# A change to a kernel

A Trainium2 kernel in raw Bass. Each change is traced through the code before it is run; then its result is given, and at the end why.

## The inputs

From the reference program:

~~~python
D_MODEL = 1024
BATCH = 1
SEQ = 1024
DEPTH = 1
DEC_BATCH = 8
DEC_SEQ = 1
PAST_LEN = 8192
PAGE_SIZE = 128
HGRN_HEADS = 8
HGRN_DK = 128
HGRN_F = HGRN_HEADS * HGRN_DK
HGRN_DV = D_MODEL // HGRN_HEADS
HGRN_V = HGRN_HEADS * HGRN_DV
HGRN_CHUNK = 64
LRU_WIDTH = D_MODEL
LRU_BLOCKS = 8
LRU_BW = LRU_WIDTH // LRU_BLOCKS
LRU_C = 8.0
CONV_W = 4
D_FF = 2816
EPS = 1e-6
IN_SPLITS = (HGRN_F, HGRN_F, HGRN_V, HGRN_V, LRU_WIDTH, LRU_WIDTH, D_MODEL, D_MODEL)
IN_WIDTH = HGRN_F * 2 + HGRN_V * 2 + LRU_WIDTH * 2 + D_MODEL * 2
kernel_name = "hgrn2_rglru_gated_macaron_step"
_drawn_inputs = setup_inputs
def setup_inputs(seed: int = 0) -> dict:
    key = jax.random.key(seed)
    ks = jax.random.split(key, 32)
    f32 = jnp.float32
    nrm = lambda k, shape, s: (jax.random.normal(k, shape, f32) * s)
    gain = lambda k, shape: 1.0 + 0.05 * jax.random.normal(k, shape, f32)
    u = jax.random.uniform(ks[20], (DEPTH, LRU_WIDTH), f32, 0.9, 0.999)
    sl = u ** (1.0 / LRU_C)
    lam = jnp.log(sl) - jnp.log1p(-sl)
    return {
        "x_prompt": nrm(ks[0], (BATCH, SEQ, D_MODEL), 1.0),
        "x_sample": nrm(ks[1], (DEC_BATCH, DEC_SEQ, D_MODEL), 1.0),
        "state_hgrn": nrm(ks[2], (DEPTH, DEC_BATCH, HGRN_HEADS, HGRN_DK, HGRN_DV), 0.5),
        "state_lru": nrm(ks[3], (DEPTH, DEC_BATCH, LRU_WIDTH), 0.5),
        "state_conv": nrm(ks[4], (DEPTH, DEC_BATCH, CONV_W - 1, LRU_WIDTH), 1.0),
        "ffn1_norm": gain(ks[5], (DEPTH, D_MODEL)),
        "ffn1_w_gate": nrm(ks[6], (DEPTH, D_MODEL, D_FF), D_MODEL ** -0.5),
        "ffn1_w_up": nrm(ks[7], (DEPTH, D_MODEL, D_FF), D_MODEL ** -0.5),
        "ffn1_w_down": nrm(ks[8], (DEPTH, D_FF, D_MODEL), D_FF ** -0.5),
        "mix_norm": gain(ks[9], (DEPTH, D_MODEL)),
        "w_in": nrm(ks[10], (DEPTH, D_MODEL, IN_WIDTH), D_MODEL ** -0.5),
        "hgrn_lower_bounds": nrm(ks[11], (DEPTH + 1, HGRN_F), 0.1),
        "hgrn_out_norm": gain(ks[12], (DEPTH, HGRN_V)),
        "conv_w": nrm(ks[13], (DEPTH, CONV_W, LRU_WIDTH), CONV_W ** -0.5),
        "conv_b": nrm(ks[14], (DEPTH, LRU_WIDTH), 0.01),
        "lru_w_a": nrm(ks[15], (DEPTH, LRU_BLOCKS, LRU_BW, LRU_BW), LRU_BW ** -0.5),
        "lru_b_a": nrm(ks[16], (DEPTH, LRU_WIDTH), 0.01),
        "lru_w_x": nrm(ks[17], (DEPTH, LRU_BLOCKS, LRU_BW, LRU_BW), LRU_BW ** -0.5),
        "lru_b_x": nrm(ks[18], (DEPTH, LRU_WIDTH), 0.01),
        "lru_lambda": lam,
        "w_a_up": nrm(ks[21], (DEPTH, HGRN_V, D_MODEL), HGRN_V ** -0.5),
        "w_b_up": nrm(ks[22], (DEPTH, LRU_WIDTH, D_MODEL), LRU_WIDTH ** -0.5),
        "w_out": nrm(ks[23], (DEPTH, D_MODEL, D_MODEL), D_MODEL ** -0.5),
        "ffn2_norm": gain(ks[24], (DEPTH, D_MODEL)),
        "ffn2_w_gate": nrm(ks[25], (DEPTH, D_MODEL, D_FF), D_MODEL ** -0.5),
        "ffn2_w_up": nrm(ks[26], (DEPTH, D_MODEL, D_FF), D_MODEL ** -0.5),
        "ffn2_w_down": nrm(ks[27], (DEPTH, D_FF, D_MODEL), D_FF ** -0.5),
        "final_norm": gain(ks[28], (D_MODEL,)),
    }
def setup_inputs(seed=0):
    import zlib
    import numpy as np
    out = dict(_drawn_inputs(seed))
    spreads = {}
    factors = {'hgrn_out_norm': 3.738, 'lru_b_a': 22.194, 'lru_b_x': 8.0, 'ffn2_norm': 3.013}
    for name, (base, spread) in spreads.items():
        noise = np.random.default_rng([zlib.crc32(name.encode()), seed]).standard_normal(out[name].shape)
        drawn = base * np.exp(spread * noise) if base else spread * noise
        out[name] = __import__('jax').numpy.asarray(drawn.astype(out[name].dtype))
    for name, factor in factors.items():
        out[name] = (out[name] * factor).astype(out[name].dtype)
    return out
~~~

## The kernel

This version passes the check below. Parts that the changes do not touch are left out, as marked.

~~~python
from contextlib import ExitStack
import concourse.bass as bass
from concourse import mybir
ALU = mybir.AluOpType
ACT = mybir.ActivationFunctionType
F32 = mybir.dt.float32
F32R = mybir.dt.float32r
BF16 = mybir.dt.bfloat16
U8 = mybir.dt.uint8
P = 128
D = 1024
KT = D // P
SEQ = 1024
DEC = 8
T = SEQ + DEC
NT = 3
TG = T // NT
# ... lines 18 to 47 left out
def tg(t):
    return slice(t * TG, (t + 1) * TG)
def wait(eng, sem, value):
    if not (isinstance(value, int) and value <= 0):
        eng.wait_ge(sem, value)
# ... lines 53 to 64 left out
def split_hi(act, k, slab, slot):
    act.wait_ge(k.slab_loaded[slab.buf], slab.pair * 16 + 16)
    act.activation(k.w_hi[slot][:, :], k.raw[slab.buf][:, :], ACT.Copy).then_inc(k.slab_hi, 1)
def split_lo(dve, k, slab, slot):
    dve.wait_ge(k.slab_hi, slab.done)
    dve.tensor_tensor(k.w_lo[slot][:, :], k.raw[slab.buf][:, :], k.w_hi[slot][:, :].bitcast(F32),
                      ALU.subtract).then_inc(k.slab_ready, 1)
# ... lines 72 to 83 left out
def norm_square(act, k, s, t, m):
    n = KT * t + m
    s.x_ready(act, t, m)
    if n >= 4:
        if (n - 4) % KT == KT - 1:
            act.wait_ge(s.mean_ready, (n - 4) // KT + 1)
        else:
            act.wait_ge(s.added, 6 * ((n - 4) // KT) + max((n - 4) % KT, 1))
    act.activation(s.square[n % 4][:, :], s.x[:, m, tg(t)], ACT.Square).then_inc(s.squared, 1)
def norm_rstd(act, k, s, t):
    act.wait_ge(s.mean_ready, t + 1)
    act.activation(s.rstd[:, tg(t)], k.bank[s.bank][:, 0:TG], ACT.Ln, bias=k.eps[:, 0:1]).then_inc(s.rstd_step, 1)
    act.wait_ge(s.rstd_step, 2 * t + 1)
    act.activation(s.rstd[:, tg(t)], s.rstd[:, tg(t)], ACT.Exp, scale=-0.5).then_inc(s.rstd_step, 1)
# ... lines 98 to 107 left out
def norm_add(eng, k, s, t, m):
    eng.wait_ge(s.squared, KT * t + m + 1)
    if m > 1:
        eng.wait_ge(s.added, 6 * t + m - 1)
    before = s.square[0] if m == 1 else s.sumsq[t % 2]
    eng.tensor_tensor(s.sumsq[t % 2][:, :], before[:, :], s.square[m % 4][:, :], ALU.add).then_inc(s.added, 1)
def norm_gpsimd(pool, k, s):
    for t in range(NT):
        wait(pool, s.mean_ready, t - 1)
        for m in range(1, KT - 1):
            norm_add(pool, k, s, t, m)
def norm_mean(pe, k, s, t):
    out = k.bank[s.bank][:, 0:TG]
    wait(pe, s.rstd_step, 2 * t - 1)
    pe.wait_ge(s.added, 6 * (t + 1))
    pe.matmul(out, k.ones_d[:, :], s.sumsq[t % 2][:, :], start=True, stop=False)
    pe.wait_ge(s.squared, KT * (t + 1))
    pe.matmul(out, k.ones_d[:, :], s.square[(KT - 1) % 4][:, :], start=False, stop=True).then_inc(s.mean_ready, 1)
def norm_apply(dve, k, s, t, m):
    if m == 0:
        dve.wait_ge(s.rstd_step, 2 * t + 2)
    dve.scalar_tensor_tensor(k.y[:, m, tg(t)], s.x[:, m, tg(t)], k.vec[:, s.gain, m:m + 1],
                             s.rstd[:, tg(t)], ALU.mult, ALU.mult).then_inc(s.h_ready, 1)
# ... lines 131 to 174 left out
def head_square_scalar(act, k, n1, n):
# ... lines 176 to 179 left out
    act.activation(n1.square[n % KT][:, :], n1.x[:, m, half(h)], ACT.Square).then_inc(n1.squared, 1)
# ... lines 181 to 185 left out
def head_mean(pe, k, n1, h):
    wait(pe, n1.rstd_step, 2 * h - 1)
    for n in range(KT * h, KT * h + KT):
        if n < KT and n % 2:
            pe.wait_ge(n1.squared_vector, n // 2 + 1)
        else:
            pe.wait_ge(n1.squared, n // 2 + 1 if n < KT else n - KT // 2 + 1)
# ... lines 193 to 203 left out
def block_part(part):
    return (slice(0, HW), slice(0, TG), slice(TG, HW))[part]
# ... lines 206 to 210 left out
    m, here, at = 2 * kappa + e, block_part(part), token_part(h, part)
# ... lines 212 to 218 left out
def head_high(act, k, s, j, kappa, part=ALL):
# ... lines 220 to 229 left out
    act.activation(s.blk_hi[j][:, kappa, here], src[:, kappa, here], ACT.Copy)\
        .then_inc(s.norm.early_hi if part == EARLY else s.norm.block_hi, 1)
def head_low(dve, k, s, j, kappa, part=ALL):
# ... lines 233 to 235 left out
    low = dve.tensor_tensor(s.blk_lo[j][:, kappa, here], src[:, kappa, here], s.blk_hi[j][:, kappa, here].bitcast(F32),
                            ALU.subtract)
# ... lines 238 to 246 left out
def head_tees(dve, k, s, kappa):
# ... lines 248 to 250 left out
    dve.tensor_tensor(t1[:, kappa, :], t3[:, kappa, :], t1[:, kappa, :], ALU.subtract).then_inc(n.tees, 1)
    dve.tensor_tensor(t3[:, kappa, :], t3[:, kappa, :], t2[:, kappa, :], ALU.subtract).then_inc(n.tees, 1)
    dve.wait_ge(n.tees, 4 * kappa + 2)
    dve.tensor_tensor(t2[:, kappa, :], t2[:, kappa, :], t1[:, kappa, :], ALU.subtract).then_inc(n.tees, 1)
    dve.wait_ge(n.tees, 4 * kappa + 3)
    dve.tensor_tensor(t4[:, kappa, :], t4[:, kappa, :], t2[:, kappa, :], ALU.subtract).then_inc(n.tees, 1)
def ffn_tensor(pe, k, s):
# ... lines 258 to 314 left out
    def down(i, last=False):
# ... lines 316 to 318 left out
        for t in range(NT):
            pe.wait_ge(s.hidden_lo, i * 4 + (3 if t == 0 else 4))
            for m in range(KT):
                n = 8 * t + m
                wait(pe, s.down_used, i * 24 + (n - 3))
                if first and n in (0, 2):
                    pe.wait_ge(s.silu if n == 0 else s.hidden, 4)
                for f in range(2):
                    done = three(pe, k.bank[DOWN_BANKS[n % 4]][:, 0:TG], ffn_weight(s, base + 2 * (m // 4) + f, m % 4),
                                 (s.hid_hi[:, f, tg(t)], s.hid_lo[:, f, tg(t)]), f == 0, f == 1)
# ... lines 329 to 345 left out
def unit_high(act, k, s, i, u):
# ... lines 347 to 371 left out
    act.activation(s.u_hi[u % 6][:, :], src, ACT.Copy).then_inc(s.unit_hi, 1)
def unit_low(dve, k, s, i, u):
# ... lines 374 to 389 left out
    dve.tensor_tensor(s.u_lo[u % 6][:, :], src, s.u_hi[u % 6][:, :].bitcast(F32), ALU.subtract).then_inc(s.unit_lo, 1)
def unit_sums(dve, k, s, i, n, places):
    s1, s3, s2, s4 = (t[:, :] for t in s.sum)
    (a11, a12), (a21, a22) = ([r[:, columns(b)] for b in range(2)] for r in k.raw)
    for place in places:
# ... lines 395 to 397 left out
        elif place == 1:
            slab_here(dve, k, s, i, 2 * n)
            out, a, b, op = s3, a21, a11, ALU.subtract
        elif place == 2:
            dve.wait_ge(s.sums, eights(i, 4 * n + 1))
            out, a, b, op = s2, s1, a11, ALU.subtract
        else:
            dve.wait_ge(s.sums, eights(i, 4 * n + 3))
            out, a, b, op = s4, a12, s2, ALU.subtract
# ... lines 407 to 411 left out
def hidden_high(act, k, s, i, n):
    f, h = hidden_part(i, n)
    act.wait_ge(s.hidden, i * 4 + (n + 1))
    act.activation(s.hid_hi[:, f, half(h)], s.gt[:, f, half(h)], ACT.Copy).then_inc(s.hidden_hi, 1)
def hidden_low(dve, k, s, i, n):
    f, h = hidden_part(i, n)
    dve.wait_ge(s.hidden_hi, i * 4 + (n + 1))
    dve.tensor_tensor(s.hid_lo[:, f, half(h)], s.gt[:, f, half(h)], s.hid_hi[:, f, half(h)].bitcast(F32),
                      ALU.subtract).then_inc(s.hidden_lo, 1)
def ffn_scalar(act, k, s):
# ... lines 422 to 451 left out
    def snap(i, up, n):
# ... lines 453 to 456 left out
        act.activation(halves(s.snap_t[n][:, :]), both(k, pair), ACT.Copy).then_inc(s.snap, 1)
# ... lines 458 to 506 left out
def ffn_vector(dve, k, s):
# ... lines 508 to 539 left out
        at = (0, 2, 1)[n]
# ... lines 541 to 556 left out
    def add(i, t, m):
        dve.wait_ge(s.down_ready, i * 24 + (8 * t + m + 1))
        dve.scalar_tensor_tensor(s.x[:, m, tg(t)], k.bank[DOWN_BANKS[(8 * t + m) % 4]][:, 0:TG], 0.5, s.x[:, m, tg(t)],
# ... lines 560 to 692 left out
def pair_high(act, k, s, j, c, p, first=False):
# ... lines 694 to 698 left out
    act.activation(s.u_hi[p][:, :], pair_source(k, s, p), ACT.Copy).then_inc(s.unit_hi, 1)
def pair_low(dve, k, s, j, c, p):
    dve.wait_ge(s.unit_hi, seven(j, c, p + 1))
    dve.tensor_tensor(s.u_lo[p][:, :], pair_source(k, s, p), s.u_hi[p][:, :].bitcast(F32), ALU.subtract)\
        .then_inc(s.unit_lo, 1)
def pair_sums(dve, k, s, j, c, places):
    s1, s3, s2, s4 = (t[:, :] for t in s.sum)
    (a11, a12), (a21, a22) = ([r[:, columns(b)] for b in range(2)] for r in k.raw)
    for place in places:
# ... lines 708 to 710 left out
        elif place == 1:
            row_slab(dve, k, j, c, 0)
            out, a, b, op = s3, a21, a11, ALU.subtract
        elif place == 2:
            dve.wait_ge(s.sums, four_of(j, c, 1))
            out, a, b, op = s2, s1, a11, ALU.subtract
        else:
            dve.wait_ge(s.sums, four_of(j, c, 3))
            out, a, b, op = s4, a12, s2, ALU.subtract
        dve.tensor_tensor(out, a, b, op).then_inc(s.sums, 1)
def snap(act, k, s, j, c, n):
    act.wait_ge(s.prod, seven(j, c, (1, 3, 4)[n]))
    act.activation(halves(s.snap_t[n][:, :]), both(k, (c, c, 1 - c)[n]), ACT.Copy).then_inc(s.snap, 1)
def mix(dve, k, s, j, c, n, to):
    at = (0, 2, 1)[n]
# ... lines 726 to 729 left out
def pair_tensor(pe, k, s, j, c, after, first=False):
# ... lines 731 to 762 left out
def plain_high(act, k, s, u):
    row = (u // 2) % 2
    row_slab(act, k, 0, u // 4, row)
    act.activation(s.u_hi[u][:, :], k.raw[row][:, columns(u % 2)], ACT.Copy).then_inc(s.unit_hi, 1)
def plain_low(dve, k, s, u):
    dve.wait_ge(s.unit_hi, u + 1)
    dve.tensor_tensor(s.u_lo[u][:, :], k.raw[(u // 2) % 2][:, columns(u % 2)], s.u_hi[u][:, :].bitcast(F32),
                      ALU.subtract).then_inc(s.unit_lo, 1)
# ... lines 771 to 826 left out
def plain_scalar(act, k, s):
    n = s.norm
    def read(n):
        tile, h = (0, 1, 3, 2, 0, 1, 2, 3)[n], n // 4
        to = (s.f, s.q, s.vb, s.sg)[tile]
        function = (ACT.Sigmoid, ACT.Silu, ACT.Copy, ACT.Silu)[tile]
# ... lines 833 to 864 left out
    for n in range(14):
        add(n)
        if n in (1, 2, 3, 4, 8, 9, 11, 12):
            plain_low(dve, k, s, (1, 2, 3, 4, 8, 9, 11, 12).index(n))
    for step in range(8):
        j, kappa = (B11, B21)[step // 4], step % 4
        head_fresh(dve, k, s, j, kappa, EARLY)
        if step < 5:
            add(14 + 2 * step)
        if kappa:
            head_low(dve, k, s, j, kappa - 1, EARLY)
        if step < 5:
            add(15 + 2 * step)
        if kappa == KAPPAS - 1:
            head_low(dve, k, s, j, kappa, EARLY)
def plain_vector(dve, k, s):
    def lows(j):
        for kappa in range(KAPPAS):
            head_low(dve, k, s, j, kappa)
    for j in (B11, B21):
        for kappa in range(KAPPAS + 1):
            if kappa < KAPPAS:
                head_fresh(dve, k, s, j, kappa, LATE)
            if kappa:
                head_low(dve, k, s, j, kappa - 1, LATE)
    for kappa in range(KAPPAS + 1):
        if kappa < KAPPAS:
            for j in (B12, B22):
                head_fresh(dve, k, s, j, kappa)
        if kappa:
            for j in (B12, B22):
# ... lines 896 to 901 stand in the diff
    for kappa in range(KAPPAS):
        head_tees(dve, k, s, kappa)
    affine(dve, k, s, 0, first=True)
    pair_sums(dve, k, s, 1, 0, range(4))
    for p in (0, 1):
        pair_low(dve, k, s, 1, 0, p)
    cumulate(dve, k, s, 0)
    lows(T2)
    keys(dve, k, s, 0)
    lows(T3)
    queries(dve, k, s, 0, first=True)
    for p in (2, 3):
        pair_low(dve, k, s, 1, 0, p)
    lows(T1)
def log_decay(act, k, s, j):
    act.wait_ge(s.f_ready, j * 1 + 1)
    act.activation(s.b[:, :], s.f[:, 0:SEQ], ACT.Ln).then_inc(s.logf, 1)
def exp_decay(act, k, s, j):
    act.wait_ge(s.cum, j * 1 + 1)
    act.activation(s.ke[:, 0:SEQ], s.b[:, :], ACT.Exp, scale=-1.0).then_inc(s.exp_minus, 1)
    act.activation(s.b[:, :], s.b[:, :], ACT.Exp).then_inc(s.exp_plus, 1)
def affine(dve, k, s, j, first=False):
    if first:
        dve.wait_ge(s.first_used, 5)
    else:
        dve.wait_ge(s.shaped, j * 5 - 3)
    dve.tensor_scalar(s.f[:, :], s.f[:, :], k.par[:, 1, bass.ds(j, 1)], k.par[:, 0, bass.ds(j, 1)],
                      ALU.mult, ALU.add).then_inc(s.f_ready, 1)
def cumulate(dve, k, s, j):
    dve.wait_ge(s.f_ready, j * 1 + 1)
    dve.tensor_copy(s.el[:, 16:24], s.f[:, SEQ:T]).then_inc(s.el_ready, 1)
    dve.wait_ge(s.logf, j * 1 + 1)
    dve.tensor_tensor_scan(s.b[:, :], k.reset[:, :], s.b[:, :], 0.0, ALU.mult, ALU.add).then_inc(s.cum, 1)
def keys(dve, k, s, j):
# ... lines 936 to 941 stand in the diff
def queries(dve, k, s, j, first=False):
    dve.wait_ge(s.exp_plus, j * 1 + 1)
    dve.tensor_copy(s.el[:, 0:16], s.b[:, CHUNK - 1:SEQ:CHUNK]).then_inc(s.el_ready, 1)
    if first:
        dve.wait_ge(s.first_used, 6)
    else:
        dve.wait_ge(s.shaped, j * 5 - 2)
        dve.wait_ge(s.taken, one_of(j, 0))
        dve.wait_ge(s.gated, j * 1)
    dve.tensor_copy(s.qe[:, SEQ:T], s.q[:, SEQ:T]).then_inc(s.qe_s, 1)
    dve.wait_ge(s.el_ready, j * 2 + 2)
    dve.wait_ge(s.qe_s, j * 1 + 1)
    dve.tensor_tensor(s.qe[:, 0:SEQ], s.q[:, 0:SEQ], s.b[:, :], ALU.mult).then_inc(s.qe_ready, 1)
def core_tensor(pe, k, s, h, n):
    def chunk_keys(n):
        tok = slice(n * P, (n + 1) * P)
        wait(pe, s.kt_used, h * 9 + n)
        pe.transpose(k.bank[4][:, 0:P], s.ke[:, tok], k.ident[:, :]).then_inc(s.kt_ready, 1)
        wait(pe, s.sc_used, h * 8 + n)
        pe.matmul(k.bank[5][:, 0:P], s.ke[:, tok], s.qe[:, tok], start=True, stop=True).then_inc(s.sc_ready, 1)
    def updates(n):
        pe.wait_ge(s.kt_used, h * 9 + (n + 1))
        wait(pe, s.u_used, h * 16 + 2 * n)
        for c in range(2):
            pe.matmul(k.bank[6][:, c * P:(c + 1) * P], s.kt[n % 2][:, c, :], s.v[:, n, :], start=True, stop=True)\
                .then_inc(s.u_ready, 1)
    def output(n):
        pe.wait_ge(s.state, h * 17 + (2 * n + 2))
        pe.wait_ge(s.sc_used, h * 8 + (n + 1))
        wait(pe, s.o_used, h * 9 + n)
        o = k.bank[7]
        for c in range(2):
            cols = slice(n * P + c * CHUNK, n * P + (c + 1) * CHUNK)
            pe.matmul(o[:, c * CHUNK:(c + 1) * CHUNK], s.s[(2 * n + c) % 4][:, :], s.qe[:, cols],
                      start=c == 0, stop=False, skip_group_check=True)
        pe.matmul(o[:, 0:P], s.v[:, n, :], s.sc[n % 2][:, :], start=False, stop=True, skip_group_check=True)\
            .then_inc(s.o_ready, 1)
    if n == 1:
        pe.wait_ge(s.v_ready, h * 3 + 3)
    if 1 <= n < 9:
        updates(n - 1)
    if 2 <= n < 10:
        output(n - 2)
    if n == 0:
        pe.wait_ge(s.ke_ready, h * 1 + 1)
        pe.wait_ge(s.qe_ready, h * 1 + 1)
        pe.wait_ge(s.v_ready, h * 3 + 1)
    if n < 8:
        chunk_keys(n)
    if n == 8:
        pe.wait_ge(s.kt_used, h * 9 + 8)
        pe.transpose(k.bank[4][0:DEC, 0:P], s.ke[:, SEQ:T], k.ident[:, :]).then_inc(s.kt_ready, 1)
    if n in (9, 10):
        q = n - 9
        pe.wait_ge(s.kt_used, h * 9 + 9)
        pe.wait_ge(s.vm_ready, h * 2 + (q + 1))
        pe.wait_ge(s.u_used, h * 16 + 16)
        pe.wait_ge(s.sc_used, h * 8 + 8)
        pe.matmul(k.bank[6 - q][:, 0:4 * P], s.kt[0][0:DEC, 0, :], s.vm[0:DEC, :, :], start=True, stop=True)\
            .then_inc(s.u_ready, 1)
    if n == 11:
        pe.wait_ge(s.ss_new, h * 8 + 8)
        pe.wait_ge(s.o_used, h * 9 + 8)
        for b in range(DEC):
            last = pe.matmul(k.bank[7][:, b:b + 1], s.ss[:, b, :], s.qe[:, SEQ + b:SEQ + b + 1], start=True, stop=True)
# ... lines 1007 to 1017 stand in the diff
    else:
        pe.wait_ge(s.taken, one_of(j, -1))
        pe.wait_ge(s.mixed, three_of(j, -1, 1))
        pe.wait_ge(s.ln, j * 3 - 3)
    pe.transpose(k.bank[5][0:DEC, 0:P], s.vb[:, SEQ:T], k.ident[:, :]).then_inc(s.vt_ready, 1)
    for n in range(TILES):
        last = pe.transpose(k.bank[6 + n // 4][:, (n % 4) * P:(n % 4 + 1) * P], s.vb[:, n * P:(n + 1) * P],
                            k.ident[:, :])
        if n % 4 == 3:
            last.then_inc(s.vt_ready, 1)
def core_scalar(act, k, s, h, n):
    if 1 <= n < 9:
        m = n - 1
        act.wait_ge(s.u_ready, h * 18 + (2 * m + 2))
        for c in range(2):
            if m >= 2:
                act.wait_ge(s.state, h * 17 + (2 * m - 1))
            act.activation(s.ue[m % 2][:, c, :], k.bank[6][:, c * P:(c + 1) * P], ACT.Identity,
                           scale=s.el[:, 2 * m + c:2 * m + c + 1]).then_inc(s.u_used, 1)
    if n < 9:
        act.wait_ge(s.kt_ready, h * 9 + (n + 1))
        if n >= 2:
            act.wait_ge(s.u_ready, h * 18 + 2 * (n - 1))
        if n < 8:
            act.activation(s.kt[n % 2][0:CHUNK, 0, :], k.bank[4][0:CHUNK, 0:P], ACT.Copy)
            act.activation(s.kt[n % 2][CHUNK:P, 1, :], k.bank[4][CHUNK:P, 0:P], ACT.Copy).then_inc(s.kt_used, 1)
        else:
            act.activation(s.kt[0][0:DEC, 0, :], k.bank[4][0:DEC, 0:P], ACT.Copy).then_inc(s.kt_used, 1)
def core_turned(act, k, s, h):
    for n in range(3):
        act.wait_ge(s.vt_ready, h * 3 + (n + 1))
        first, tiles, rows = ((TILES, 1, DEC), (0, 4, P), (4, 4, P))[n]
        act.activation(s.v[0:rows, first:first + tiles, :].rearrange("p a d -> p (a d)"),
                       k.bank[5 + n][0:rows, 0:tiles * P], ACT.Copy).then_inc(s.v_ready, 1)
def core_vector(dve, k, s, h, n):
# ... lines 1053 to 1058 left out
    if 1 <= n < 9:
        for c in (2 * (n - 1), 2 * (n - 1) + 1):
            dve.wait_ge(s.u_used, h * 16 + (c + 1))
            dve.wait_ge(s.state, h * 17 + (c + 1))
            dve.scalar_tensor_tensor(s.s[(c + 1) % 4][:, :], s.s[c % 4][:, :], s.el[:, c:c + 1],
                                     s.ue[(n - 1) % 2][:, c % 2, :], ALU.mult, ALU.add).then_inc(s.state, 1)
    if n < 8:
        wait_apart(dve, s.sc_ready, h * 8 + (n + 1), s.dve_passed)
        dve.copy_predicated(s.sc[n % 2][:, :], k.mask[:, :], k.bank[5][:, 0:P]).then_inc(s.sc_used, 1)
    if n in (8, 9):
        q = n - 8
        if q:
            dve.wait_ge(s.u_ready, h * 18 + 17)
        dve.tensor_tensor(s.vm[0:DEC, :, :], s.v[0:DEC, 8:9, :].to_broadcast((DEC, 4, P)),
                          k.ident[0:DEC, 4 * q:4 * q + 4].unsqueeze(2).to_broadcast((DEC, 4, P)),
                          ALU.mult).then_inc(s.vm_ready, 1)
    if n in (9, 10):
        q = n - 9
        dve.wait_ge(s.u_ready, h * 18 + (17 + q))
        dve.wait_ge(s.ss_loaded, h * 16 + 16)
        for b in range(4 * q, 4 * q + 4):
            dve.scalar_tensor_tensor(s.ss[:, b, :], s.ss[:, b, :], s.el[:, 16 + b:17 + b],
                                     k.bank[6 - q][:, (b % 4) * P:(b % 4 + 1) * P],
                                     ALU.mult, ALU.add).then_inc(s.ss_new, 1)
    if n == 11:
        dve.wait_ge(s.o_ready, h * 9 + 9)
        dve.tensor_copy(s.qe[:, SEQ:T], k.bank[7][:, 0:DEC]).then_inc(s.o_used, 1)
        wait(dve, s.pstate_stored, h * 16)
        dve.wait_ge(s.state, h * 17 + 17)
        dve.tensor_copy(s.s_out[:, :], s.s[0][:, :]).then_inc(s.pstate_ready, 1)
def finish_square(act, k, s, h):
    act.wait_ge(s.o_used, h * 9 + 9)
# ... lines 1091 to 1096 stand in the diff
        act.activation(s.sq[:, tg(t)], k.bank[MEAN_BANKS[t]][:, 0:TG], ACT.Ln, bias=k.eps[:, 0:1]).then_inc(s.ln, 1)
def finish_rstd(act, k, s, h):
    act.wait_ge(s.ln, h * 3 + 3)
    act.activation(s.sq[:, :], s.sq[:, :], ACT.Exp, scale=-0.5).then_inc(s.rstd, 1)
def finish_vector(dve, k, s, h, first=False):
    o = s.qe[:, :]
    dve.wait_ge(s.rstd, h * 1 + 1)
    dve.scalar_tensor_tensor(o, o, k.vec[:, GO, bass.ds(h, 1)], s.sq[:, :], ALU.mult, ALU.mult).then_inc(s.scaled, 1)
    dve.wait_ge(s.scaled, h * 1 + 1)
    if first:
        dve.wait_ge(s.first_used, 8)
    else:
        dve.wait_ge(s.shaped, h * 5)
    dve.tensor_tensor(s.sq[:, :], o, s.sg[:, :], ALU.mult).then_inc(s.gated, 1)
def store_states(sp, k, s, h):
    sp.wait_ge(s.ss_new, h * 8 + 8)
    sp.wait_ge(s.o_ready, h * 9 + 9)
    sp.dma_start(k.hgrn_s[bass.ds(h, 1)].rearrange("a p c -> p (a c)"),
                 s.ss[:, :, :].rearrange("p b d -> p (b d)")).then_inc(s.ss_stored, 16)
    sp.wait_ge(s.pstate_ready, h * 1 + 1)
    sp.dma_start(k.hgrn_p[bass.ds(h, 1)].rearrange("a p c -> p (a c)"), s.s_out[:, :]).then_inc(s.pstate_stored, 16)
def load_states(sp, k, s, h):
    wait(sp, s.ss_stored, h * 16)
    sp.dma_start(s.ss[:, :, :].rearrange("p b d -> p (b d)"),
                 k.state_hgrn[bass.ds(h, 1)].rearrange("a p c -> p (a c)")).then_inc(s.ss_loaded, 16)
def store_out(sp, k, s, h):
    sp.wait_ge(s.gated, h * 1 + 1)
    sp.dma_start(k.oa_dram[bass.ds(h, 1)].rearrange("a p t -> p (a t)"), s.sq[:, :]).then_inc(s.o_stored, 16)
def store_gates(sp, k, s, j):
    sp.wait_ge(s.gate_shaped, j * 3 - 21)
    sp.wait_ge(s.taken, one_of(j, 0))
    sp.dma_start(k.sg_dram[bass.ds(j * 2 - 16, 2)].rearrange("a p t -> p a t"), s.sgt[:, :, :])\
# ... lines 1129 to 1132 left out
def lru_tensor(pe, k, s, b, t):
# ... lines 1134 to 1136 left out
    wait(pe, s.gates_used, b * 6 + (2 if t == 2 else 0))
    for c in range(2):
        pe.matmul(k.bank[4 + 2 * c + t % 2][:, 0:TG], s.lw[:, c, :], s.xc[:, tg(t)],
                  start=True, stop=True).then_inc(s.gates_ready, 1)
def lru_gpsimd(pool, k, s):
    def block(b):
        wait(pool, s.gates_ready, b * 6)
# ... lines 1144 to 1149 left out
def lru_gates(act, k, s, b, t):
    for c, (dst, bias) in enumerate(((s.rb, BA), (s.ib, BX))):
        wait_apart(act, s.gates_ready, b * 6 + (2 * t + c + 1), s.act_passed)
        act.activation(dst[:, tg(t)], k.bank[4 + 2 * c + t % 2][:, 0:TG], ACT.Sigmoid,
# ... lines 1154 to 1157 left out
def lru_power(act, k, s, b):
# ... lines 1159 to 1163 left out
    wait(act, s.z_stored, b * 16)
# ... lines 1165 to 1168 left out
def lru_conv(dve, k, s, j, rounds):
# ... lines 1170 to 1174 left out
    for n in rounds:
        if n == 0:
            dve.wait_ge(s.mixed, three_of(j, 0, 0))
            wait(dve, s.gated_in, b * 1)
# ... lines 1179 to 1204 left out
    dve.tensor_tensor(s.ib[:, :], s.ib[:, :], s.tb[:, :], ALU.mult).then_inc(s.driven, 1)
    dve.wait_ge(s.driven, b * 1 + 1)
    dve.tensor_tensor_scan(s.tb[:, 0:SEQ], s.rb[:, 0:SEQ], s.ib[:, 0:SEQ], 0.0, ALU.mult, ALU.add).then_inc(s.states, 1)
    dve.tensor_tensor(s.tb[:, SEQ:T], s.rb[:, SEQ:T], k.h0[:, one, :].rearrange("p a b -> p (a b)"), ALU.mult)\
        .then_inc(s.states, 1)
    dve.wait_ge(s.states, b * 5 + 2)
    dve.tensor_tensor(s.tb[:, SEQ:T], s.tb[:, SEQ:T], s.ib[:, SEQ:T], ALU.add).then_inc(s.states, 1)
    dve.wait_ge(s.states, b * 5 + 3)
    dve.tensor_copy(k.lru_out[:, one, 0:1].rearrange("p a b -> p (a b)"), s.tb[:, SEQ - 1:SEQ]).then_inc(s.states, 1)
    dve.tensor_copy(k.lru_out[:, one, 1:9].rearrange("p a b -> p (a b)"), s.tb[:, SEQ:T]).then_inc(s.states, 1)
    dve.wait_ge(s.gelued, b * 1 + 1)
    dve.wait_ge(s.taken, one_of(j, -1))
    dve.tensor_tensor(s.z[:, :], s.tb[:, :], s.yb[:, :], ALU.mult).then_inc(s.ob_ready, 1)
HGRN, LAST_HGRN, LRU = range(3)
def groups(engine, body):
    body(1, HGRN, True)
    with engine.Fori(2, HEADS) as j:
        body(j, HGRN)
    body(HEADS, LAST_HGRN)
    body(HEADS + 1, LRU)
    with engine.Fori(HEADS + 2, GROUPS - 1) as j:
        body(j, LRU)
    body(GROUPS - 1, LRU, True)
def mid_tensor(pe, k, s):
    def group(j, kind, edge=False):
        first = kind == HGRN and edge
        def beside_core(half):
            if half == 0:
                core_turn(pe, k, s, j, first)
            elif half <= 12:
                core_tensor(pe, k, s, j - 1, half - 1)
        def beside_lru(half):
# ... lines 1237 to 1243 stand in the diff
        else:
            pair_tensor(pe, k, s, j, 0, beside_lru)
        pair_tensor(pe, k, s, j, 1, beside_finish)
        if kind == LAST_HGRN:
            pe.wait_ge(s.ln, 3 * HEADS)
    plain_tensor(pe, k, s)
    groups(pe, group)
def mid_scalar(act, k, s):
    def ahead(j, c, ps, edge=False):
        if not edge:
            for p in ps:
                pair_high(act, k, s, j, c, p)
    def shape(j, c, n, to, function, done):
        act.wait_ge(s.mixed, three_of(j, c, n + 1))
        act.activation(to, to, function).then_inc(done, 1)
    def take(j, c, to, function):
        act.wait_ge(s.prod, seven(j, c, 7))
        act.activation(halves(to), both(k, c), function).then_inc(s.taken, 1)
    def core_pair(j, kind, first):
        h = j - 1
        pair_high(act, k, s, j, 0, 6, first)
        core_turned(act, k, s, h)
        if first:
            act.wait_ge(s.zeroed, 5)
        for hf in range(1, 14):
            n = hf - 1
            if hf in (1, 5, 7):
                snap(act, k, s, j, 0, (1, 5, 7).index(hf))
            if n < 9:
                core_scalar(act, k, s, h, n)
            p = {2: 0, 3: 1, 8: 2, 9: 3, 11: 4, 12: 5}.get(hf)
# ... lines 1275 to 1284 left out
        if kind == HGRN:
            shape(j, 0, 0, s.q[:, half(0)], ACT.Silu, s.shaped)
            wait(act, s.qe_ready, j * 1)
# ... lines 1288 to 1311 left out
    def head_pair(j):
# ... lines 1313 to 1329 left out
        take(j, 1, s.vb[:, half(1)], ACT.Copy)
    def recurrent_pair(j, kind, edge):
# ... lines 1332 to 1347 left out
        snap(act, k, s, j, 1, 2)
        if edge:
            ups_high(act, k, s, 1)
            for m in range(2):
                oa_high(act, k, s, m)
        ahead(j + 1, 0, (3, 4, 5), edge)
        if kind == LRU:
            act.wait_ge(s.ob_ready, j - 8)
        take(j, 1, s.yb[:, half(1)], ACT.Gelu_apprx_tanh)
        act.wait_ge(s.mixed, three_of(j, 1, 1))
        act.activation(s.yb[:, half(0)], s.snap_t[0][:, :], ACT.Gelu_apprx_tanh).then_inc(s.gelued, 1)
    def group(j, kind, edge=False):
        if kind == LRU:
            lru_pair(j)
        else:
            core_pair(j, kind, kind == HGRN and edge)
        if kind == HGRN:
            head_pair(j)
        else:
            recurrent_pair(j, kind, kind == LRU and edge)
    plain_scalar(act, k, s)
    groups(act, group)
def mid_vector(dve, k, s):
    def ahead(j, c, ps, edge=False):
        if not edge:
            for p in ps:
                pair_low(dve, k, s, j, c, p)
    def sums(j, c, places, edge=False):
        if not edge:
            pair_sums(dve, k, s, j, c, places)
    def core_pair(j, kind, first):
        h = j - 1
        if first:
            dve.wait_ge(s.prod, PLAIN)
            for n in range(2):
                dve.memset(s.kt[n][:, :, :], 0.0).then_inc(s.zeroed, 1)
            dve.wait_ge(s.zeroed, 5)
        else:
            pair_low(dve, k, s, j, 0, 6)
        to = ((s.q[:, half(0)], s.f[:, half(1)], s.f[:, half(0)]) if kind == HGRN else
              (s.sgt[:, 0, half(0)], s.sgt[:, 1, half(1)], s.sgt[:, 1, half(0)]))
        for hf in range(1, 13):
            core_vector(dve, k, s, h, hf - 1)
            if first:
                for p in {1: (4, 5), 2: (6,)}.get(hf, ()):
                    pair_low(dve, k, s, 1, 0, p)
                if 3 <= hf < 7:
                    head_low(dve, k, s, T4, hf - 3)
            if hf in (3, 9, 11):
                n = (3, 9, 11).index(hf)
                dve.wait_ge(s.ke_ready if n else s.qe_ready, j * 1)
                if n == 1 and kind == LAST_HGRN:
                    dve.wait_ge(s.vt_ready, 3 * HEADS)
                mix(dve, k, s, j, 0, n, to[n])
            if hf in (4, 5, 6, 7):
                sums(j, 1, (hf - 4,))
            p = {2: 0, 3: 1, 8: 2, 9: 3, 11: 4, 12: 5}.get(hf)
            if p is not None:
                pair_low(dve, k, s, j, 1, p)
    def lru_pair(j):
        b = j - 9
        pair_low(dve, k, s, j, 0, 6)
        lru_conv(dve, k, s, j, (0, 1, 2))
        dve.wait_ge(s.sg_stored, j * 16 - 128)
        mix(dve, k, s, j, 0, 0, s.sgt[:, 0, half(0)])
        lru_conv(dve, k, s, j, (3,))
        ahead(j, 1, (0, 1))
        sums(j, 1, range(4))
        mix(dve, k, s, j, 0, 1, s.sgt[:, 1, half(1)])
        ahead(j, 1, (2, 3))
        lru_gated(dve, k, s, b)
        mix(dve, k, s, j, 0, 2, s.sgt[:, 1, half(0)])
        ahead(j, 1, (4, 5))
    def head_pair(j, first):
# ... lines 1422 to 1427 stand in the diff
        mix(dve, k, s, j, 1, 0, s.vb[:, half(0)])
        ahead(j + 1, 0, (0,))
        keys(dve, k, s, j)
        ahead(j + 1, 0, (1,))
        finish_vector(dve, k, s, h, first)
        queries(dve, k, s, j)
        ahead(j + 1, 0, (2,))
        dve.wait_ge(s.gated, j * 1)
        mix(dve, k, s, j, 1, 1, s.sg[:, half(1)])
        ahead(j + 1, 0, (3,))
        ahead(j + 1, 0, (4,))
        mix(dve, k, s, j, 1, 2, s.sg[:, half(0)])
        ahead(j + 1, 0, (5,))
    def recurrent_pair(j, kind, edge):
        pair_low(dve, k, s, j, 1, 6)
# ... lines 1443 to 1448 stand in the diff
        mix(dve, k, s, j, 1, 0, s.snap_t[0][:, :])
        ahead(j + 1, 0, (0, 1), edge)
        if kind == LAST_HGRN:
            finish_vector(dve, k, s, j - 1)
            dve.wait_ge(s.zeroed, 6)
        else:
            lru_tail(dve, k, s, j)
        if edge:
            ups_low(dve, k, s, 0)
        ahead(j + 1, 0, (2,), edge)
        if kind == LRU:
            dve.wait_ge(s.conv, j * 8 - 64)
        mix(dve, k, s, j, 1, 1, s.xr[:, 3 + HW:3 + T])
        if edge:
            ups_low(dve, k, s, 1)
        ahead(j + 1, 0, (3, 4), edge)
        mix(dve, k, s, j, 1, 2, s.xr[:, 3:3 + HW])
        ahead(j + 1, 0, (5,), edge)
    def group(j, kind, edge=False):
        first = kind == HGRN and edge
        if kind == LRU:
            lru_pair(j)
        else:
            core_pair(j, kind, first)
        if kind == HGRN:
            head_pair(j, first)
        else:
            recurrent_pair(j, kind, kind == LRU and edge)
    plain_vector(dve, k, s)
    groups(dve, group)
def mid_sync(sp, k, s):
    for row in range(2):
# ... lines 1481 to 1495 left out
    def group(j, kind, edge=False):
        last = kind == LRU and edge
# ... lines 1498 to 1505 left out
        if kind != LRU:
# ... lines 1507 to 1511 left out
        if kind != LRU:
# ... lines 1513 to 1520 left out
        if kind == LRU and not last:
# ... lines 1522 to 1540 left out
def oa_high(act, k, s, m):
    act.wait_ge(s.oa_loaded[m // 2], 32)
    act.activation(k.h_hi[:, m, :], k.h_f[:, m, :], ACT.Copy).then_inc(s.oa_hi, 1)
def oa_low(dve, k, s, m):
    dve.wait_ge(s.oa_hi, m + 1)
    dve.tensor_tensor(k.h_lo[:, m, :], k.h_f[:, m, :], k.h_hi[:, m, :].bitcast(F32), ALU.subtract).then_inc(s.oa_lo, 1)
def ob_high(act, k, s, m):
    act.wait_ge(s.ob_loaded[m // 2], 32)
    act.activation(s.ob_hi[m // 2][:, m % 2, :], s.ob_f[m // 2][:, m % 2, :], ACT.Copy).then_inc(s.ob_hi_done, 1)
def ob_low(dve, k, s, m):
    dve.wait_ge(s.ob_hi_done, m + 1)
    dve.tensor_tensor(s.ob_lo[m // 2][:, m % 2, :], s.ob_f[m // 2][:, m % 2, :],
                      s.ob_hi[m // 2][:, m % 2, :].bitcast(F32), ALU.subtract).then_inc(s.ob_lo_done, 1)
def ups_tensor(pe, k, s):
    for c in range(KT):
        pe.wait_ge(k.slab_ready, c + 1)
        if c == 0:
            for b in range(4):
                pe.wait_ge(s.oa_lo, 2 * b + 2)
                for t in range(NT):
# ... lines 1561 to 1564 left out
                    last = product(pe, k, k.bank[t][:, 0:TG], 0, k.h_hi, k.h_lo, tg(t), range(2 * b, 2 * b + 2))
# ... lines 1566 to 1568 left out
        for t in range(NT):
            pe.wait_ge(s.up_used, 3 * c + t - 2)
            product(pe, k, k.bank[t][:, 0:TG], c % 4, k.h_hi, k.h_lo, tg(t)).then_inc(s.up_ready, 1)
            if c == 2:
                lru_tensor(pe, k, s, KT - 1, t)
    for c in range(KT):
        pe.wait_ge(k.slab_ready, KT + c + 1)
        for t in range(NT):
            pe.wait_ge(s.up_used, 3 * (KT + c) + t - 2)
            for m in range(KT):
                if c == 0 and t == 0 and m % 2 == 0:
                    pe.wait_ge(s.ob_lo_done, m + 2)
                x = (s.ob_hi[m // 2][:, m % 2, tg(t)], s.ob_lo[m // 2][:, m % 2, tg(t)])
                last = three(pe, k.bank[t][:, 0:TG], weight(k, c % 4, m), x, m == 0, m == KT - 1)
# ... lines 1583 to 1606 left out
def ups_vector(dve, k, s):
# ... lines 1608 to 1612 left out
    for u in range(UPS):
        m = u % KT
        for t in range(NT):
            dve.wait_ge(s.up_ready, 3 * u + t + 1)
            dve.wait_ge(s.sg_loaded[u % 2], 16 * (u // 2) + 16)
            if u >= KT:
                wait(dve, s.m_ready, 3 * m + t)
            dve.tensor_tensor(s.mtb[:, :] if u >= KT else k.m[:, m, tg(t)], s.sgs[u % 2][:, tg(t)], k.bank[t][:, 0:TG], ALU.mult)\
                .then_inc(s.up_used, 1)
            if u >= KT:
                dve.wait_ge(s.up_used, 3 * u + t + 1)
                dve.tensor_tensor(k.m[:, m, tg(t)], k.m[:, m, tg(t)], s.mtb[:, :], ALU.add).then_inc(s.m_ready, 1)
# ... lines 1625 to 1694 left out
def m_part(m, t):
    return (slice(None), m, slice(None) if t is None else tg(t)), m + (t or 0) + 1
def m_high(act, k, s, m, t=None):
    at, count = m_part(m, t)
    act.wait_ge(s.up_ready, 3 * KT)
    act.wait_ge(s.m_ready, 3 * m + (3 if t is None else t + 1))
    act.activation(k.h_hi[at], k.m[at], ACT.Copy).then_inc(s.m_hi, 1)
def m_low(dve, k, s, m, t=None):
    at, count = m_part(m, t)
    dve.wait_ge(s.m_hi, count)
    dve.tensor_tensor(k.h_lo[at], k.m[at], k.h_hi[at].bitcast(F32), ALU.subtract).then_inc(s.m_lo, 1)
# ... lines 1706 to 1740 left out
def out_vector(dve, k, s):
    f2 = s.ffn
    def add(n):
        c, t = out_unit(n)
        dve.wait_ge(s.unit_ready, n + 1)
        dve.tensor_tensor(k.x[:, c, tg(t)], k.x[:, c, tg(t)], k.bank[n % 3][:, 0:TG], ALU.add).then_inc(s.unit_used, 1)
# ... lines 1747 to 1776 left out
def out_tensor(pe, k, s):
    for n in range(OUT_UNITS):
# ... lines 1779 to 1782 left out
        wait(pe, s.unit_used, n - 2)
        product(pe, k, k.bank[n % 3][:, 0:TG], c % 4, k.h_hi, k.h_lo, tg(t)).then_inc(s.unit_ready, 1)
# ... lines 1785 to 1790 left out
def params_vector(dve, k, s, part):
# ... lines 1792 to 1798 left out
    if part == 0:
# ... lines 1800 to 1802 left out
        then(dve.tensor_tensor(e0, l0, mx, ALU.subtract))
        then(dve.tensor_tensor(e1, l1, mx, ALU.subtract))
# ... lines 1805 to 1824 left out
def build(nc, x_t, w_slabs, lru_w, vec, state_hgrn, state_lru, state_conv, consts,
# ... lines 1826 to 1833 left out
    class Region:
        def __init__(self, start, end):
            self.at, self.end = start, end
        def put(self, name, shape, dtype):
            size = {F32: 4, F32R: 4, BF16: 2, U8: 1}[dtype]
            for n in shape[1:]:
                size *= n
            t = nc.alloc_sbuf_tensor_at(name, list(shape), dtype, offset=self.at)
            self.at += (size + 31) // 32 * 32
            assert self.at <= self.end, (name, self.at, self.end)
            return t
# ... lines 1845 to 1851 left out
    k.ident, k.ones_d, k.ones_h = (k.consts[:, n, :] for n in range(3))
# ... lines 1853 to 1863 left out
    second = acts.end
# ... lines 1865 to 1876 left out
    end = 229344
    def blocks(prefix, regions):
        hi, lo, f = [None] * 8, [None] * 8, [None] * 8
        for region, names in regions:
            for name in names:
# ... lines 1882 to 1884 left out
                if to is lo:
                    f[j] = Region(at, end).put(f"{prefix}_blk_f{j}", [P, KAPPAS, HW], F32)
# ... lines 1887 to 1897 left out
    def hidden_tiles(prefix, region):
        hid_hi = region.put(f"{prefix}_hid_hi", [P, 2, T], F32R)
        at = region.at
        return dict(hid_hi=hid_hi, hid_lo=region.put(f"{prefix}_hid_lo", [P, 2, T], F32R),
                    gt=Region(at, end).put(f"{prefix}_gt", [P, 2, T], F32))
    def sums(prefix, region):
        return [region.put(f"{prefix}_sum{n}", [P, 4 * P], F32) for n in range(4)]
    def norm_tiles(prefix, region, rstd=True):
        fields = dict(rstd=region.put(f"{prefix}_rstd", [P, T], F32)) if rstd else {}
        fields["square"] = [region.put(f"{prefix}_square{n}", [P, TG], F32) for n in range(4)]
        fields["sumsq"] = [region.put(f"{prefix}_sumsq{n}", [P, TG], F32) for n in range(2)]
        return fields
    r = Region(hidden, ring.at)
    n1_all = Region(hidden, end).put("n1_squares", [P, KT, HW], F32)
# ... lines 1912 to 1914 left out
    r = Region(slots, end)
# ... lines 1916 to 1920 left out
    k.ffn1["sum"] = sums("f1", Region(r.at, end))
    k.ffn1["snap_t"] = [Region(r.at + 8192 + 2080 * n, end).put(f"f1_snap{n}", [P, HW], F32) for n in range(3)]
    k.ffn1.update(blk_hi=k.ffn1["blk_hi"][:7] + [r.put("f1_blk_hi7", [P, KAPPAS, HW], F32R)],
                  blk_lo=k.ffn1["blk_lo"][:7] + [r.put("f1_blk_lo7", [P, KAPPAS, HW], F32R)])
    r, late = Region(hidden, ring.at), Region(slots, end)
    k.ffn2 = ring_slots("f2", Region(198400, end), late)
    k.ffn2["sum"] = sums("f2", Region(late.at, end))
    snaps = [Region(late.at + 8192 + 2080 * n, end).put(f"f2_snap{n}", [P, HW], F32) for n in range(2)]
    k.ffn2.update(blocks("f2", ((Region(8704, second), "hi2 lo2 hi3 lo3 hi6 lo6 hi4 hi5".split()),
                                (r, "hi0 lo0 lo4 lo5".split()), (late, "hi7 lo7 hi1 lo1".split()))))
    assert late.at <= 198400
    r = Region(198400 + 8192, end)
    n2_tiles = norm_tiles("n2", Region(r.at, end), rstd=False)
    k.ffn2.update(hidden_tiles("f2", r))
    n2_tiles["rstd"] = r.put("n2_rstd", [P, T], F32)
    k.ffn2["snap_t"] = snaps + [r.put("f2_snap2", [P, HW], F32)]
    n3_tiles = norm_tiles("n3", Region(181888, 198400))
    w1, w2 = hidden + 2 * KAPPAS * HW * 4, slots + 7 * 4096 + 3 * 2080 + 8192
    k.mid = blocks("mix", ((Region(8704, 8704 + ACTS), "hi2 hi3 hi4 hi5".split()),
                           (Region(8704 + ACTS, second), "lo2 lo3 lo4 lo5".split()),
                           (Region(second, hidden), "hi0 lo0 hi1 lo1".split()),
                           (Region(hidden, ring.at), "hi6 lo6 hi7 lo7".split())))
    r = Region(slots, w2)
    k.mid.update(u_hi=[], u_lo=[])
    places = [(r, n) for n in range(7)] + [(Region(w2 + 7 * 4128 + 32, end), 7)]
    for region, n in places:
        k.mid.u_hi.append(region.put(f"mix_u_hi{n}", [P, 4 * P], F32R))
        k.mid.u_lo.append(region.put(f"mix_u_lo{n}", [P, 4 * P], F32R))
    nm_tiles = norm_tiles("nm", Region(r.at, w2))
    k.mid.snap_t = [r.put(f"mix_snap{n}", [P, HW], F32) for n in range(3)]
    k.mid.sum = sums("mix", r)
    r = Region(w2, end)
    k.mid.f = r.put("f", [P, T], F32)
    xr = r.at
    k.mid.b = r.put("b", [P, SEQ], F32)
    r.at = xr + 4160
    gates_at = r.at
# ... lines 1958 to 1965 stand in the diff
    k.mid.el = r.put("el", [P, 24], F32)
    k.mid.ue = [r.put(f"ue{n}", [P, 2, P], F32) for n in range(2)]
    r = Region(w1, ring.at)
    k.mid.v = r.put("v", [P, TILES + 1, P], F32)
    k.mid.ss = r.put("ss", [P, DEC, P], F32)
    k.mid.vm = r.put("vm", [P, 4, P], F32)
# ... lines 1972 to 1977 stand in the diff
    k.mid.yb = Region(w2, xr).put("yb", [P, T], F32)
    for name in ("xc", "rb", "tb", "z", "ib"):
        k.mid[name] = r.put(name, [P, T], F32)
    r = Region(w1, ring.at)
    k.mid.lru_w = r.put("lru_w", [P, 2, KT, P], F32)
    k.mid.lw = r.put("lw", [P, 2, P], F32)
    r = Region(slots + 8 * 4096, w2)
    k.mid.sgs = [r.put(f"sgs{n}", [P, T], F32) for n in range(2)]
    k.mid.mtb = r.put("mtb", [P, TG], F32)
    k.mid.update(ob_hi=[], ob_lo=[], ob_f=[])
    for b in range(4):
        at = hidden + 16512 * b if b < 2 else w2 + 16512 * (b - 2)
        k.mid.ob_hi.append(Region(at, end).put(f"ob_hi{b}", [P, 2, T], F32R))
        k.mid.ob_lo.append(Region(at + 8256, end).put(f"ob_lo{b}", [P, 2, T], F32R))
        k.mid.ob_f.append(Region(at + 8256, end).put(f"ob_f{b}", [P, 2, T], F32))
    with ExitStack() as ctx:
        k.pair = [ctx.enter_context(nc.psum_tensor(f"banks{n}", [P, 2, 512], F32)) for n in range(4)]
        k.bank = [k.pair[n // 2][:, n % 2, :] for n in range(8)]
        def sem(name):
            return ctx.enter_context(nc.semaphore(name))
        def stage(prefix, names, **fields):
            s = Names(**fields)
            for name in names.split():
                s[name] = sem(f"{prefix}_{name}")
            return s
        k.slab_loaded = [sem("slab_loaded0"), sem("slab_loaded1")]
        for name in ("slab_hi", "slab_ready", "x_spilled", "vec_loaded", "consts_loaded", "lru_w_loaded",
                     "states_loaded", "reset_ready", "par_ready", "stored"):
            k[name] = sem(name)
        x_loaded = [sem(f"x_loaded{n}") for n in range(KT)]
        MEAN = "squared added mean_ready rstd_step"
        HEAD = "fresh block_hi block_lo tees"
# ... lines 2010 to 2012 left out
        n1 = stage("n1", "squared squared_vector added rstd_step " + HEAD, gain=G1, x=k.x1, x_loaded=x_loaded,
# ... lines 2014 to 2016 left out
        w = stage("w", "unit_hi unit_lo sums prod snap mixed taken shaped gate_shaped gelued first_used "
                  "kt_ready kt_used sc_ready sc_used u_ready u_used state o_ready o_used ss_new ss_loaded ss_stored "
                  "pstate_ready pstate_stored vm_ready squared mean_ready ln rstd scaled gated o_stored f_ready logf "
# ... lines 2020 to 2022 left out
                  norm=nm, gate_up_done=f1.prod, down_used=f1.down_used, ffn_unit_lo=f1.unit_lo, **k.mid)
# ... lines 2024 to 2053 left out
        def _(sp):
# ... lines 2055 to 2070 left out
            for t, m, n in pieces:
                sp.wait_ge(n3.h_ready, t * KT + n)
                sp.dma_start(y_out[:, m:n, tg(t)], k.y[:, m:n, tg(t)]).then_inc(k.stored, 16)
# ... lines 2074 to 2181 left out
~~~

## The check

Each version is built for the chip and then run in the instruction-level simulator with its race detector on. The run must end, and the outputs must be finite and agree with the reference within bounds. A version can fail by a data race, a semaphore race, a deadlock, NaN or inf, wrong values, a read of memory that it has not written, or a refusal by the build. The simulator fills memory that was never written with NaN and refuses most reads of bytes that still belong to an earlier tile.

## Change 1, to the kernel above

~~~diff
--- before.py
+++ after.py
@@ -896,6 +896,7 @@
                 head_low(dve, k, s, j, kappa - 1)
     dve.wait_ge(k.reset_ready, 2)
     dve.wait_ge(k.consts_loaded, 16)
+    dve.tensor_copy(k.ones_hr[:, :], k.ones_h)
     dve.tensor_copy(k.mask[:, :], k.consts[:, 3, :]).then_inc(s.zeroed, 1)
     for n in range(2):
         dve.memset(s.sc[n][:, :], 0.0).then_inc(s.zeroed, 1)
@@ -936,6 +937,7 @@
     dve.wait_ge(s.el_ready, j * 2 + 1)
     dve.tensor_scalar(s.f[:, :], s.f[:, :], -1.0, 1.0, ALU.mult, ALU.add).then_inc(s.key, 1)
     dve.wait_ge(s.key, j * 1 + 1)
+    wait(dve, s.mean_ready, j * 3)
     dve.tensor_copy(s.ke[:, SEQ:T], s.f[:, SEQ:T])
     dve.wait_ge(s.exp_minus, j * 1 + 1)
     dve.tensor_tensor(s.ke[:, 0:SEQ], s.ke[:, 0:SEQ], s.f[:, 0:SEQ], ALU.mult).then_inc(s.ke_ready, 1)
@@ -1007,11 +1009,12 @@
         last.then_inc(s.o_ready, 1)
 MEAN_BANKS = (4, 5, 7)
 def core_means(pe, k, s, h):
-    pe.wait_ge(s.squared, h * 1 + 1)
+    pe.wait_ge(s.squared, h * 3 + 3)
     pe.wait_ge(s.kt_used, h * 9 + 9)
     for t in range(NT):
-        pe.matmul(k.bank[MEAN_BANKS[t]][:, 0:TG], k.ones_h[:, :], s.sq[:, tg(t)], start=True, stop=True)\
-            .then_inc(s.mean_ready, 1)
+        out = k.bank[MEAN_BANKS[t]][:, 0:TG]
+        pe.matmul(out, k.ones_hr[:, :], s.sq_hi[:, tg(t)], start=True, stop=False)
+        pe.matmul(out, k.ones_hr[:, :], s.sq_lo[:, tg(t)], start=False, stop=True).then_inc(s.mean_ready, 1)
 def core_turn(pe, k, s, j, first=False):
     if first:
         pe.wait_ge(s.first_used, 8)
@@ -1091,6 +1094,11 @@
     wait(act, s.scaled, h * 1)
     wait(act, s.o_stored, h * 16)
     act.activation(s.sq[:, :], s.qe[:, :], ACT.Square).then_inc(s.squared, 1)
+    act.wait_ge(s.squared, h * 3 + 1)
+    act.activation(s.sq_hi[:, :], s.sq[:, :], ACT.Copy).then_inc(s.squared, 1)
+def finish_low(dve, k, s, h):
+    dve.wait_ge(s.squared, h * 3 + 2)
+    dve.tensor_tensor(s.sq_lo[:, :], s.sq[:, :], s.sq_hi[:, :].bitcast(F32), ALU.subtract).then_inc(s.squared, 1)
 def finish_log(act, k, s, h):
     for t in range(NT):
         act.wait_ge(s.mean_ready, h * 3 + (t + 1))
@@ -1237,7 +1245,7 @@
             if half in (5, 7, 9):
                 lru_tensor(pe, k, s, j - 9, (half - 5) // 2)
         def beside_finish(half):
-            if half == 1 and kind != LRU:
+            if half == 3 and kind != LRU:
                 core_means(pe, k, s, j - 1)
         if kind == LAST_HGRN or kind == HGRN:
             pair_tensor(pe, k, s, j, 0, beside_core, first)
@@ -1422,6 +1430,7 @@
         h = j - 1
         affine(dve, k, s, j)
         pair_low(dve, k, s, j, 1, 6)
+        finish_low(dve, k, s, h)
         sums(j + 1, 0, range(4))
         cumulate(dve, k, s, j)
         dve.wait_ge(s.vt_ready, j * 3)
@@ -1443,6 +1452,7 @@
         if kind == LAST_HGRN:
             dve.wait_ge(s.qe_ready, HEADS)
             dve.memset(s.xr[:, 0:3], 0.0).then_inc(s.zeroed, 1)
+            finish_low(dve, k, s, j - 1)
         sums(j + 1, 0, range(4), edge)
         if kind == LRU:
             lru_mult2(dve, k, s, j - 9)
@@ -1958,8 +1968,10 @@
     k.mid.q = r.put("q", [P, T], F32)
     k.mid.vb = r.put("vb", [P, T], F32)
     k.mid.sg = r.put("sg", [P, T], F32)
+    k.mid.sq_hi = Region(r.at, end).put("sq_hi", [P, T], F32R)
     k.mid.ke = r.put("ke", [P, T], F32)
     k.mid.qe = r.put("qe", [P, T], F32)
+    k.mid.sq_lo = Region(r.at, end).put("sq_lo", [P, T], F32R)
     k.mid.sq = r.put("sq", [P, T], F32)
     ninth = r.at
     k.mid.sc = [r.put(f"sc{n}", [P, P], F32) for n in range(2)]
@@ -1972,6 +1984,7 @@
     k.mid.s = [r.put(f"s{n}", [P, P], F32) for n in range(4)]
     k.mid.s_out = r.put("s_out", [P, P], F32)
     k.mid.kt = [r.put(f"kt{n}", [P, 2, P], F32) for n in range(2)]
+    k.ones_hr = r.put("ones_hr", [P, P], F32R)
     k.mid.sgt = Region(gates_at, end).put("sgt", [P, 2, T], F32)
     k.mid.xr = Region(xr, gates_at).put("xr", [P, T + 3], F32)
     r = Region(gates_at + 2 * 4128, end)
~~~

### Trace

**Step 1. The hunks, in order.**
- `plain_vector`: new DVE copy of `k.ones_h` into `k.ones_hr`, with no increment.
- `keys`: DVE waits for `mean_ready` >= 3j before writing `s.ke[:, SEQ:T]`.
- `core_means`: waits `squared` >= 3h+3. Two F32R matmuls per t into banks 4, 5, 7, one increment per t.
- `finish_square`: ACT adds a rounded copy into `sq_hi`. New `finish_low` on DVE writes `sq_lo`. `squared` now counts three per head.
- `beside_finish`: means move from half 1 to half 3.
- `head_pair` and the LAST_HGRN branch of `recurrent_pair`: call `finish_low`.
- Layout: `sq_hi` at the address of `ke`, `sq_lo` at that of `sq`, `ones_hr` [P, P] F32R after `kt`.

**Step 2. Counts of `squared`.** For h=0, ACT makes 1, waits for 1, makes 2; DVE waits for 2 and makes 3; PE waits for 3. For h=3 the values are 10, 11, 12, and for h=7 they are 22, 23, 24. Can head h's first increment precede head h-1's third? `wait(act, s.scaled, h * 1)` needs `finish_vector` of head h-1, which DVE issues after that head's `finish_low` and which itself depends on the means. The count stays ordered.

**Step 3. `sq_lo` over `sq`.** Both start at the `r.at` left by `qe`, and both hold 4128 bytes. `sq - sq_hi` is written element on element, so the in-place subtraction is sound. `finish_log` overwrites `s.sq[:, tg(t)]` only after `mean_ready` >= 3h+t+1, and that increment sits on the second matmul of piece t. Closed.

**Step 4. `sq_hi` over `ke`.** Is PE still reading `ke` when ACT writes `sq_hi`? ACT waits `o_used` >= 9h+9. DVE raises it after `o_ready` 9h+9, which PE raises at n == 11, past the `ke` transpose at n == 8 and the score matmuls. PE matmuls complete in program order by the Trainium skill's page on TensorE, so those reads are over.

Next writers: `keys` writes the decode columns after `mean_ready` >= 3j, which is 3h+3 for h=j-1. `exp_decay` writes `s.ke[:, 0:SEQ]` from ACT and waits only for `cum`. Whether `finish_log` precedes it on ACT lies in the omitted lines 1313 to 1329, so nothing is concluded from it.

**Step 5. Half 3 and the queues.** DVE meets `finish_low` after `pair_low(j, 1, 6)`, having already produced `o_used` in `core_vector` at n == 11. The PE work ahead of half 3 uses lows that `core_pair` issued. ACT's place for `finish_square` and the snaps is not printed. No cycle can be shown from the printed lines.

**Step 6. Operands and accumulation.** `k.ones_h` is an SBUF slice of `consts`, and the copy comes after `consts_loaded` >= 16. Both matmul operands are F32R. Each piece is TG = 1032/3 = 344 fp32 columns, 1376 bytes in a 2 KiB bank. `start=True` then `start=False` forms one group per bank. The two matmuls name disjoint SBUF tiles as moving operands, `sq_hi` and `sq_lo`.

**Step 7. Address of `ones_hr`.** The region starts at w1 = hidden + 2·KAPPAS·HW·4. `KAPPAS` is 4 (the `step // 4, step % 4` loop agrees) and HW = 516, so w1 = hidden + 16512. From w1:
- `v`: 9·512 = 4608, ending at 4608.
- `ss`: 4096, ending at 8704.
- `vm`: 2048, ending at 10752.
- four `s` tiles: 2048, ending at 12800.
- `s_out`: 512, ending at 13312.
- two `kt` tiles: 2048, ending at 15360.
- `ones_hr`: 512, occupying w1+15360 to w1+15872.

The build placed four blocks of 8256 bytes, "hi6 lo6 hi7 lo7", in `Region(hidden, ring.at)`. Taken in that order, hi7 covers w1 to w1+8256 and lo7 covers w1+8256 to w1+16512. They end above `ones_hr`, so space is no obstacle. However, `ones_hr` lies inside `lo7`, at byte 7104 of it. That is element 1776, or kappa 3, columns 228 to 355.

**Step 8. Is `lo7` dead when the copy runs?** The other tenants of these bytes show its lifetime. `kt` also lies in `lo7`, and its first writer is guarded: `dve.wait_ge(s.prod, PLAIN)` precedes `dve.memset(s.kt[n][:, :, :], 0.0)`. That memset is in the first `core_pair`, after all of `plain_vector`. Later use of this block would collide with `kt`, so block 7 serves the plain products and PE may read it until `prod` reaches PLAIN.

The new copy stands far earlier. Just before it DVE finishes `head_low` for B12 and B22 through kappa 3, then waits only for `reset_ready` >= 2 and `consts_loaded` >= 16. Neither is raised by a PE product.

**Step 9. Does another line order it?** Earlier DVE waits in `head_low` concern hi parts from ACT; their omitted portions belong to producing those blocks and cannot show that PE has consumed the last kappa just written. The waits in `head_tees` come after the copy. PE's plain products wait for block and unit lows, while the copy has no increment and follows the block's own low signals. A PE read of `lo7` at kappa 3 is therefore unordered against the DVE write to columns 228 to 355.

**Step 10. What the values would do.** If the copy lands before the PE reads, small residues become the constant of `ones_h` and the plain products go wrong. If `lo7` were instead written after the copy, `ones_hr` would be spoiled. Both follow from the same overlap. The unordered pair is what the race detector should meet first, during the first plain pass and before any output is compared.

**Step 11. Forecast.** The counts, the `sq_lo` alias and the bank use hold up. The placement of `exp_decay` and of half 3 on ACT remains unseen. The early `ones_hr` write into a block that neighbouring `kt` may touch only after `prod` >= PLAIN is the decisive fault. A data race between the DVE copy and PE matmul reads is expected, with wrong values as the less likely report.

Verdict before the run: it fails with a data race (chance of passing: 8 in 100).

### Result

The version failed with a data race.

~~~text
RaceCondition: Single-core race (core 0)
WRITE(ones_hr_264) without proper synchronization with prior op WRITE(mix_blk_lo7_207) which is DVE instruction #833, but this WRITE is only synchronized with DVE instructions through #830.
Prior Instruction I-4026 : DVE TensorTensor wait:S[nm_block_hi]>=15 out=[dt.float32r@mix_blk_lo7_207_set+1548:[[2064, 128], [1, 516]]] in=[dt.float32@mix_blk_f3_192_set+1548:[[2064, 128], [1, 516]], dt.float32@mix_blk_hi7_206_set+1548:[[2064, 128], [1, 516]]] op=AluOpType.subtract  update:S[nm_block_lo]++1
Current Instruction I-4031 : DVE TensorCopy wait:S[consts_loaded]>=16 out=[dt.float32r@ones_hr_264_set:[[128, 128], [1, 128]]] in=[dt.float32@consts_53_set+256:[[512, 128], [1, 128]]] 
~~~

## Trying a fix

Steps 7 to 9 found the overlap and the early copy. The message pairs the copy I-4031 with DVE write #833, I-4026, at offset 1548 of `mix_blk_lo7_207`, covered only through #830. The copy belongs behind `dve.wait_ge(s.prod, PLAIN)`, which covers that write and the PE reads.

~~~diff
--- before.py
+++ after.py
@@ -897,5 +897,4 @@
     dve.wait_ge(k.reset_ready, 2)
     dve.wait_ge(k.consts_loaded, 16)
-    dve.tensor_copy(k.ones_hr[:, :], k.ones_h)
     dve.tensor_copy(k.mask[:, :], k.consts[:, 3, :]).then_inc(s.zeroed, 1)
     for n in range(2):
@@ -1388,4 +1387,5 @@
         if first:
             dve.wait_ge(s.prod, PLAIN)
+            dve.tensor_copy(k.ones_hr[:, :], k.ones_h)
             for n in range(2):
                 dve.memset(s.kt[n][:, :, :], 0.0).then_inc(s.zeroed, 1)
~~~

The adjacent `kt` tile also reaches kappa 3 of `lo7`, and its memset behind the same wait passed before. The copy precedes `finish_low` on DVE, whose third `squared` increment releases `core_means`, so PE sees the constant. No count or address changes. The main risk is a second fault that the first hid: `exp_decay` writing `ke` over `sq_hi`, or half 3 meeting unseen ACT order. Chance of passing: 80 in 100.

The patched version passed the check.

The run confirms that moving the copy removes the reported race and that no other fault showed; the patched version was not run on a chip. The patch cures the fault and keeps every other line of the change. It gives up only the early issue of the copy. That `dve.wait_ge(s.prod, PLAIN)` covers #833 and the PE reads rests on the left-out value of `PLAIN` and body of `plain_tensor`. The doubt about `exp_decay` raised no report.

## Why change 1 failed

The deciding rule comes from the message: two overlapping writes by DVE need a wait or an explicit drain between them even though they are on one engine, and issue order alone does not supply it. Before the change the memset of `kt`, which also lies over this block, stood behind `dve.wait_ge(s.prod, PLAIN)`, and no core tile lay on the bytes of `ones_hr`.

A chip would likely be harmed through another pair. No printed line holds the early copy behind the PE reads of `lo7`, and constants would replace residues there. The message does not name that pair, and its damage was not run.

The trace in hindsight. Steps 7 and 8 decided it: the overlap, kappa 3 and columns 228 to 355 recount correctly, as does the missing `prod` guard. The pair was missed.
Step 10 is false in "The unordered pair is what the race detector should meet first", meaning the PE read of step 9. The reported pair is two DVE writes. Step 10 supposes `lo7` written after the copy, but no step asked whether DVE's own earlier write was complete. Step 11 repeats the mistake in "A data race between the DVE copy and PE matmul reads is expected": the kind of failure was right, the pair was not.
Step 9's PE read rests on the left-out `plain_tensor`, and step 8's claim about `reset_ready` on an unprinted increment. The block order in step 7 was assumed; the message confirms `lo7`.
The doubts on `exp_decay` and half 3 raised no report in the patched version, which keeps both. No second fault showed.

To carry over. When a new tile is placed over bytes of an older block and filled by an added instruction, check that waits before it cover both the last reader and the last writer of those bytes, including a writer a few instructions earlier on the same engine.
